# A change to a kernel

A Trainium2 kernel in Tile for eight cores. Each change is traced through the code before it is run; then its result is given, and at the end why.

## The inputs

From the reference program:

~~~python
D_MODEL = 2048
BATCH = 1
SEQ = 256
DEPTH = 1
CHUNK = 64
Q_BLOCK = 128
FOX_HEADS = 8
FOX_HEAD_DIM = 128
DIFF_HEADS = 8
DIFF_QK_DIM = 64
DIFF_HEAD_DIM = 2 * DIFF_QK_DIM
ROPE_DIM = DIFF_QK_DIM // 4
ROPE_THETA = 500000.0
D_FF = 5504
CONV_WIDTH = 3
EPS = 1e-6
NEG_INF = -1e30
FOX_W = FOX_HEADS * FOX_HEAD_DIM
DIFF_W = DIFF_HEADS * DIFF_HEAD_DIM
MIX_W = FOX_W + DIFF_W
IN_COLS = 3 * FOX_W + FOX_HEADS + 3 * DIFF_W
kernel_name = "hybrid_fox_diffattn_convffn"
_drawn_inputs = setup_float32
def setup_float32(seed: int = 0) -> dict:
    key = jax.random.key(0)
    ks = jax.random.split(key, 20)
    f32 = jnp.float32
    nrm = lambda k, shape, s: jax.random.normal(k, shape, f32) * s
    gain = lambda k, shape: 1.0 + 0.02 * jax.random.normal(k, shape, f32)
    return {
        "x": jax.random.normal(ks[0], (BATCH, SEQ, D_MODEL), f32),
        "norm1_g": gain(ks[1], (DEPTH, D_MODEL)),
        "w_in": nrm(ks[2], (DEPTH, D_MODEL, IN_COLS), D_MODEL ** -0.5),
        "b_forget": 3.0 + 0.5 * jax.random.normal(ks[3], (DEPTH, FOX_HEADS), f32),
        "fox_q_g": gain(ks[4], (DEPTH, FOX_HEAD_DIM)),
        "fox_k_g": gain(ks[5], (DEPTH, FOX_HEAD_DIM)),
        "diff_q_g": gain(ks[6], (DEPTH, DIFF_QK_DIM)),
        "diff_k_g": gain(ks[7], (DEPTH, DIFF_QK_DIM)),
        "lam_q1": nrm(ks[8], (DEPTH, DIFF_QK_DIM), 0.1),
        "lam_k1": nrm(ks[9], (DEPTH, DIFF_QK_DIM), 0.1),
        "lam_q2": nrm(ks[10], (DEPTH, DIFF_QK_DIM), 0.1),
        "lam_k2": nrm(ks[11], (DEPTH, DIFF_QK_DIM), 0.1),
        "diff_subln_g": gain(ks[12], (DEPTH, DIFF_HEAD_DIM)),
        "w_out": nrm(ks[13], (DEPTH, MIX_W, D_MODEL), MIX_W ** -0.5),
        "norm2_g": gain(ks[14], (DEPTH, D_MODEL)),
        "w_up": nrm(ks[15], (DEPTH, D_MODEL, 2 * D_FF), D_MODEL ** -0.5),
        "conv_w": nrm(ks[16], (DEPTH, CONV_WIDTH, 2 * D_FF), CONV_WIDTH ** -0.5),
        "conv_b": nrm(ks[17], (DEPTH, 2 * D_FF), 0.02),
        "w_down": nrm(ks[18], (DEPTH, D_FF, D_MODEL), D_FF ** -0.5),
    }
def setup_float32(seed=0):
    import zlib
    import numpy as np
    out = dict(_drawn_inputs(seed))
    spreads = {}
    factors = {'norm1_g': 2.754,
     'fox_q_g': 8.0,
     'fox_k_g': 8.0,
     'diff_q_g': 4.749,
     'diff_k_g': 5.14,
     'lam_k1': 8.0,
     'lam_q2': 8.0,
     'diff_subln_g': 5.8,
     'norm2_g': 4.179,
     'conv_b': 4.385}
    for name, (base, spread) in spreads.items():
        noise = np.random.default_rng([zlib.crc32(name.encode()), seed]).standard_normal(out[name].shape)
        drawn = base * np.exp(spread * noise) if base else spread * noise
        out[name] = __import__('jax').numpy.asarray(drawn.astype(out[name].dtype))
    for name, factor in factors.items():
        out[name] = (out[name] * factor).astype(out[name].dtype)
    return out
def setup_inputs():
    return {k: jnp.asarray(v).astype(jnp.bfloat16) for k, v in setup_float32(0).items()}
~~~

## The kernel

This version passes the check below.

~~~python
import numpy as np
import ml_dtypes
import concourse.bass as bass
from concourse import mybir
F32 = mybir.dt.float32
BF = mybir.dt.bfloat16
HF = mybir.dt.float16
ALU = mybir.AluOpType
ACTF = mybir.ActivationFunctionType
AX = mybir.AxisListType
ET = mybir.EngineType
GROUP = [list(range(8))]
EPS = 1e-6
S8 = ("core_a", "core_b", "hbm")
def input_shard_spec():
    return {
        "w_out": (None, None, S8),
        "w_down": (None, None, S8),
        "norm2_g": (None, S8),
        "norm1_g": (None, S8),
        "x": (None, None, S8),
    }
NF = 48
def _tables():
    cf = np.zeros((2, 128, NF), np.float32)
    cb = np.zeros((2, 128, 256), np.float32)
    p = np.arange(128)
    inv = 500000.0 ** (-np.arange(0, 16, 2, dtype=np.float32) / np.float32(16))
    for t in range(2):
        fox = 1.0 if t == 0 else 0.0
        nm = np.zeros(128) if t == 0 else ((p % 64) < 16).astype(np.float32)
        cf[t, :, 0] = fox
        cf[t, :, 1] = 1 - fox
        cf[t, :, 2] = fox * 128 ** -0.5
        cf[t, :, 3] = (1 - fox) * 64 ** -0.5
        cf[t, :, 4] = 1.0 if t == 0 else (p < 64)
        cf[t, :, 5] = 0.0 if t == 0 else (p >= 64)
        cf[t, :, 6] = (1 / 128 if t == 0 else 1 / 64) ** 0.5
        cf[t, :, 7] = EPS
        cf[t, :, 8] = nm
        cf[t, :, 9] = 1 - nm
        cf[t, :, 10] = -0.5 * (1 - fox)
        cf[t, :, 11] = 1.0
        for b in range(2):
            ang = (p + 128 * b).astype(np.float32)[:, None] * inv[None, :]
            cf[t, :, 16 + 16 * b : 24 + 16 * b] = np.cos(ang) if t else 1.0
            cf[t, :, 24 + 16 * b : 32 + 16 * b] = np.sin(ang) if t else 0.0
        cf[t, :, 12] = -fox
        ok = (p[None, :] <= p[:, None]) if t == 0 else ((p[None, :] // 64) <= (p[:, None] // 64))
        m = np.where(ok, 0.0, -1e30)
        cb[t, :, 0:128] = m
        cb[t, :, 128:256] = -fox * (p[:, None] <= p[None, :])
    return cf, cb.astype(ml_dtypes.bfloat16), np.eye(128, dtype=ml_dtypes.bfloat16), np.eye(128, dtype=np.float16)
def _pb(ap, n):
    return ap[0:1, :].broadcast_to([128, n])
def kernel(tc, ins, outs):
    nc = tc.nc
    V, A, P, T, SP = nc.vector, nc.scalar, nc.gpsimd, nc.tensor, nc.sync
    x, w_in, w_out = ins["x"], ins["w_in"], ins["w_out"]
    w_up, w_down, out = ins["w_up"], ins["w_down"], outs[0]
    cf_np, cb_np, id_np, idh_np = _tables()
    cf_d = nc.inline_tensor(cf_np, name="cfconst")
    cb_d = nc.inline_tensor(cb_np, name="cbconst")
    id_d = nc.inline_tensor(id_np, name="idconst")
    idh_d = nc.inline_tensor(idh_np, name="idhconst")
    def rsq(dst, src, eps, scale=-0.5):
        A.activation(dst, src, ACTF.Ln, bias=eps)
        return A.activation(dst, dst, ACTF.Exp, scale=scale)
    def sync_after(inst, prev):
        tc.add_manual_dep(inst, prev.name, mybir.DependencyInfo(mybir.DependencyClass.Sync, mybir.DependencyReason.DATA), reason="pace")
    with tc.sbuf_pool(name="sb", bufs=1) as sb, tc.tile_pool(name="ps", bufs=2, space=bass.MemoryType.PSUM) as ps:
        def st(shape, dt, name):
            return sb.tile(shape, dt, name=name)
        def pst(shape, dt, tag):
            return ps.tile(shape, dt, tag=tag, name="ps" + tag, bufs={"v": 1, "x": 1}.get(tag, 2))
        ident = st([128, 128], BF, "ident")
        identh = st([128, 128], HF, "identh")
        g1r = st([2, 128], BF, "g1r")
        g2r = st([2, 128], BF, "g2r")
        xo = st([128, 2, 256], BF, "xo")
        SP.dma_start(out=xo[:], in_=x[0].rearrange("(b p) c -> p b c", p=128))
        A.dma_start(out=ident[:], in_=id_d[:, :])
        A.dma_start(out=g1r[:], in_=ins["norm1_g"][0, :].rearrange("(k p) -> k p", p=128))
        A.dma_start(out=identh[:], in_=idh_d[:, :])
        prow = st([1, 640], BF, "prow")
        for nm, o, n in [("fox_q_g", 0, 128), ("fox_k_g", 128, 128), ("diff_q_g", 256, 64), ("diff_k_g", 320, 64)]:
            P.dma_start(out=prow[:, o : o + n], in_=ins[nm][0:1, :])
        wo = st([128, 16, 256], BF, "wo")
        def ldo(c):
            return wo[:, 4 * c : 4 * c + 4], w_out[0, 512 * c : 512 * c + 512, :].rearrange("(k p) c -> p k c", p=128)
        o_, i_ = ldo(0)
        SP.dma_start(out=o_, in_=i_)
        wq = sb.tile([128, 16, 512], BF, name="wq", tag="wq")
        wv = st([128, 16, 256], BF, "wv")
        wz = st([128, 16, 2], BF, "wz")
        cf = st([128, NF], F32, "cf")
        cb = st([128, 256], BF, "cb")
        pid = SP.partition_id()
        ty = pid // 4
        jj = pid % 4
        qoff = ty * 3080 + jj * 256
        goff = pid * 688
        hold = {}
        def wsl(k0, kn, off, n):
            return w_in[0, k0 * 128 : (k0 + kn) * 128, bass.ds(off, n)].rearrange("(k p) c -> p k c", p=128)
        def ldw(k0, kn, j):
            dst = wq[:, k0 : k0 + kn, 256 * j : 256 * j + 256] if j < 2 else wv[:, k0 : k0 + kn, :]
            return SP.dma_start(out=dst, in_=wsl(k0, kn, qoff + 1024 * j, 256))
        sp_order = tc.manual_schedule(engines={ET.SP})
        sp_order.__enter__()
        SP.dma_start(out=cf[:], in_=cf_d[bass.ds(ty, 1), :, :].rearrange("a p f -> (a p) f"))
        ldw(0, 4, 0)
        ldw(0, 4, 1)
        hold["x"] = ldw(4, 4, 0)
        ldw(4, 4, 1)
        for c in range(2, 4):
            ldw(4 * c, 4, 0)
            ldw(4 * c, 4, 1)
        SP.dma_start(out=wz[:], in_=wsl(0, 16, jj * 2 + 3072, 2))
        bfr = st([128, 2], BF, "bfr")
        SP.dma_start(out=bfr[:], in_=_pb(ins["b_forget"][:, bass.ds(jj * 2, 2)], 2))
        ldw(0, 8, 2)
        SP.dma_start(out=cb[:], in_=cb_d[bass.ds(ty, 1), :, :].rearrange("a p f -> (a p) f"))
        ldw(8, 8, 2)
        cvr = st([11, 4, 128], BF, "cvr")
        V.memset(cvr[:], 0.0)
        pace = []
        def paced(out_, in_, depth=3):
            i = SP.dma_start(out=out_, in_=in_)
            if len(pace) >= depth:
                sync_after(_ins(i), _ins(pace[-depth]))
            pace.append(i)
            return i
        for c in range(1, 4):
            paced(*ldo(c))
        wu = st([128, 16, 1376], BF, "wu")
        def ldu(c0, c1):
            for g in range(2):
                for c in range(4):
                    paced(wu[:, 4 * c : 4 * c + 4, 688 * g + c0 : 688 * g + c1],
                          w_up[0, 512 * c : 512 * c + 512, bass.ds(goff + 5504 * g + c0, c1 - c0)].rearrange("(k p) c -> p k c", p=128))
        ldu(0, 256)
        for g in range(2):
            o = goff + 5504 * g
            SP.dma_start(out=cvr[5 * g : 5 * g + 5, 0:3, :], in_=ins["conv_w"][0, :, bass.ds(o, 640)].rearrange("j (i p) -> i j p", p=128))
            SP.dma_start(out=cvr[5 * g : 5 * g + 5, 3, :], in_=ins["conv_b"][0, bass.ds(o, 640)].rearrange("(i p) -> i p", p=128))
            SP.dma_start(out=cvr[10:11, 0:3, 64 * g : 64 * g + 48], in_=ins["conv_w"][0:1, :, bass.ds(o + 640, 48)])
            SP.dma_start(out=cvr[10:11, 3, 64 * g : 64 * g + 48], in_=ins["conv_b"][0:1, bass.ds(o + 640, 48)])
        ldu(256, 512)
        ldu(512, 688)
        wd = st([128, 8, 6, 256], BF, "wd")
        for r in range(8):
            paced(wd[:, r, 0:5], w_down[0, r * 688 : r * 688 + 640, :].rearrange("(k p) c -> p k c", p=128), 2)
        paced(wd[0:48, :, 5, :], w_down[0].rearrange("(r q) c -> q r c", q=688)[640:688], 2)
        sp_order.__exit__(None, None, None)
        subr = st([128, 1], BF, "subr")
        def small_loads(gate):
            def pd(**kw):
                sync_after(_ins(P.dma_start(**kw)), gate)
            for nm, o, n in [("lam_q1", 384, 64), ("lam_k1", 448, 64), ("lam_q2", 512, 64), ("lam_k2", 576, 64)]:
                pd(out=prow[:, o : o + n], in_=ins[nm][0:1, :])
            pd(out=subr[:], in_=ins["diff_subln_g"][0, :].rearrange("(p o) -> p o", o=1))
            pd(out=g2r[:], in_=ins["norm2_g"][0, :].rearrange("(k p) -> k p", p=128))
            P.memset(vb[:, :, :, 0:2], 0.0)
            P.memset(wl[:, :, 48:64], 0.0)
            for b in range(2):
                P.memset(act[b][2][:], 0.0)
        A.preload_act_table_set("natural_log_exp_and_others")
        fl, dl, ffs, dds, m0, m1, ssc, epc, nmc, omc, mhd, one, nfx = (cf[:, i : i + 1] for i in range(13))
        onesb = st([128, 128], BF, "onesb")
        V.memset(onesb[:], 1.0)
        onef = st([1, 1], F32, "onef")
        V.memset(onef[:], 1.0)
        def warm(n):
            w = pst([128, 512], F32, "v")
            for _ in range(n):
                T.matmul(w[:, 0:256], wrm[:, 0:128], wrm[:], start=True, stop=True)
        gt = st([128, 4], F32, "gt")
        wrm = st([128, 256], BF, "wrm")
        V.memset(wrm[:], 0.0)
        junk = st([128, 256], BF, "junk")
        ssp = st([128, 2], F32, "ssp")
        sxa = st([128, 8, 2], F32, "sxa")
        ssx = st([128, 2], F32, "ssx")
        r1 = st([128, 2], F32, "r1")
        epr = st([128, 2], F32, "epr")
        epe = st([128, 1], F32, "epe")
        V.memset(epe[:], EPS)
        cco = st([128, 2], F32, "cco")
        V.memset(cco[:], 1.0)
        xTb = st([128, 8, 2, 2, 128], HF, "xT")
        xTo = st([128, 2, 2, 128], HF, "xTo")
        G = st([128, 2, 128], F32, "G")
        gcol = st([128, 4], F32, "gcol")
        CC = st([128, 2, 2, 16], HF, "CC")
        SS = st([128, 2, 2, 16], HF, "SS")
        Gr = st([128, 2, 16], F32, "Gr")
        gsub = st([128, 1], F32, "gsub")
        U = st([128, 128], F32, "U")
        kT = st([128, 2, 256], HF, "kT")
        vS = st([128, 2, 256], HF, "vS")
        lf = st([128, 2, 2], F32, "lf")
        Ms = [st([128, 8, 2, 128], HF, f"M{b}") for b in range(2)]
        Xs = [[st([128, 8, 128], HF, f"X{b}{h}") for h in range(2)] for b in range(2)]
        x1 = [st([128, 2, 128], HF, f"x1{b}") for b in range(2)]
        R2 = [st([128, 128], F32, f"R2{b}") for b in range(2)]
        vb = st([128, 6, 2, 258], BF, "vb")
        cvf = st([128, 4, 11], F32, "cvf")
        wl = st([128, 16, 112], BF, "wl")
        act = [[st([128, 2, 128], BF, f"act{b}{g}") for g in range(3)] for b in range(2)]
        ATw = sb.tile([128, 4, 8, 2, 128], BF, name="ATw", tag="wq")
        ATx = [st([128, 8, 2, 128], BF, f"ATx{g}") for g in range(2)]
        AT = [[ATw[:, g] for g in range(3)], [ATw[:, 3], ATx[0][:], ATx[1][:]]]
        fs = [st([128, 256], BF, f"fs{b}") for b in range(2)]
        fax = st([128, 2, 2048], BF, "fax")
        def gather(dst, src, stream, pat="R p f -> S p R f"):
            with tc.collective(replica_groups=GROUP, shared_outs=[dst[:]], sems=1, stream=stream) as cc:
                inc = cc.remote_dma_broadcast_einops(dst[:], src, remote_sem=cc.sems[0], repeat=pat)
                cc.wait_inc(cc.sems[0], inc, acquire=[dst[:]])
        def xown(b):
            pt = pst([128, 2, 128], BF, "t")
            for k in range(2):
                T.transpose(pt[:, k], xo[:, b, k * 128 : (k + 1) * 128], ident[:])
            i = V.tensor_tensor(xTo[:, b], pt[:], gt[:, 0:2].unsqueeze(2).broadcast_to([128, 2, 128]), ALU.mult)
            if b:
                gather(xTb, xTo[:], "xt", "R p b h f -> S p R b h f")
            return i
        def ssq():
            for b in range(2):
                A.activation(junk[:], xo[:, b], ACTF.Square, scale=2048 ** -0.5, accum_out=ssp[:, b : b + 1])
            gather(sxa, ssp[:], "ssx")
        def ssqfin():
            V.tensor_reduce(ssx[:], sxa[:].rearrange("p r b -> p b r"), AX.X, ALU.add)
            rsq(r1[:], ssx[:], epe[:])
            V.tensor_scalar(epr[:], ssx[:], EPS, EPS, ALU.add, ALU.mult)
        def xT(b, k):
            return xTb[:, k // 2, b, k % 2]
        qks = [pst([128, 512], F32, "a") for _ in range(2)]
        def qkp(b, k0, k1):
            for k in range(k0, k1):
                T.matmul(qks[b][:], xT(b, k), wq[:, k], start=(k == 0), stop=(k == 15))
        def gains():
            pg = pst([128, 384], F32, "s")
            T.matmul(pg[:], onesb[0:1, :], prow[:, 0:384], start=True, stop=True)
            for j in range(2):
                s_f, s_d = (ffs, dds) if j == 0 else (fl, dl)
                V.tensor_scalar(G[:, j].rearrange("p (a b) -> p a b", a=2), pg[:, 256 + 64 * j : 320 + 64 * j].unsqueeze(1).broadcast_to([128, 2, 64]), s_d, None, ALU.mult)
                V.scalar_tensor_tensor(G[:, j], pg[:, 128 * j : 128 * j + 128], s_f, G[:, j], ALU.mult, ALU.add)
            V.tensor_scalar(Gr[:], G[:, :, 0:16], dl, fl, ALU.mult, ALU.add)
            for b in range(2):
                cs = cf[:, 16 + 16 * b : 24 + 16 * b].unsqueeze(1).broadcast_to([128, 2, 8])
                sn = cf[:, 24 + 16 * b : 32 + 16 * b].unsqueeze(1).broadcast_to([128, 2, 8])
                for hh in range(2):
                    P.tensor_tensor(CC[:, b, :, 8 * hh : 8 * hh + 8], Gr[:, :, 8 * hh : 8 * hh + 8], cs, ALU.mult)
                    P.tensor_tensor(SS[:, b, :, 8 * hh : 8 * hh + 8], Gr[:, :, 8 * hh : 8 * hh + 8], sn, ALU.mult)
        def gains_p():
            P.tensor_copy(out=U[:], in_=cb[:, 128:256])
            P.tensor_scalar(gsub[:], subr[:], 0.8, dl, ALU.mult, ALU.mult)
            P.tensor_scalar(gsub[:], gsub[:], fl, None, ALU.add)
        def gains_col():
            pt = pst([128, 2], F32, "s")
            for j in range(2):
                T.matmul(pt[:, j : j + 1], G[0:1, j], onef[:], start=(j == 0), stop=True, skip_group_check=True)
            V.tensor_scalar(gcol[:, 0:2], pt[:], omc, nmc, ALU.mult, ALU.add)
            V.tensor_scalar(gcol[:, 2:3], gcol[:, 0:1], m0, None, ALU.mult)
            V.tensor_scalar(gcol[:, 3:4], gcol[:, 0:1], m1, None, ALU.mult)
        ls = st([128, 4], F32, "ls")
        lp = st([128, 2, 64], F32, "lp")
        nl = st([128, 1], F32, "nl")
        def lam_a():
            pl = pst([128, 4, 64], F32, "s")
            T.matmul(pl[:], onesb[0:1, :], prow[:, 384:640].rearrange("p (a b) -> p a b", a=4), start=True, stop=True)
            V.tensor_copy(out=lp[:], in_=pl[:, 0:4:2])
            V.tensor_tensor(lp[:], lp[:], pl[:, 1:4:2], ALU.mult)
            V.tensor_reduce(ls[:, 0:2], lp[:], AX.X, ALU.add)
        def lam_b():
            A.activation(ls[:, 2:4], ls[:, 0:2], ACTF.Exp)
        def lam_c():
            V.scalar_tensor_tensor(nl[:], ls[:, 3:4], -0.2, ls[:, 2:3], ALU.add, ALU.subtract)
            V.tensor_scalar(cco[:, 1:2], nl[:], dl, None, ALU.mult)
        class Blk:
            pass
        B_ = [Blk(), Blk()]
        for b in range(2):
            z = B_[b]
            z.sq = st([128, 512], F32, f"sq{b}")
            z.ss = st([128, 8], F32, f"ss{b}")
            z.se = st([128, 8], F32, f"se{b}")
            z.y = st([128, 512], HF, f"y{b}")
            z.t1 = st([128, 2, 4, 16], HF, f"t1{b}")
            z.t2 = st([128, 2, 4, 16], HF, f"t2{b}")
            z.z = st([128, 2], F32, f"z{b}")
            z.za = st([128, 2], F32, f"za{b}")
            z.qm = st([128, 2, 2, 128], HF, f"qm{b}")
            z.pr = st([128, 2, 2, 128 * (b + 1)], HF, f"pr{b}")
            z.mx = st([128, 4], F32, f"mx{b}")
            z.sm = st([128, 4], F32, f"sm{b}")
            z.dg = st([128, 4, 128], HF, f"dg{b}")
            z.aT = st([128, 2, b + 1, 128], HF, f"aT{b}")
            z.so = st([128, 2, 128], BF, f"so{b}")
            z.rs = st([128, 2, 128], F32, f"rs{b}")
            z.mo = st([128, 2, 128], HF, f"mo{b}")
            z.xg = st([128, 2, 128], HF, f"xg{b}")
            z.sx = st([128, 2, 128], BF, f"sx{b}")
            z.srow = st([1, 128], BF, f"srow{b}")
            z.sall = st([1, 8, 128], BF, f"sall{b}")
            z.s = [None, None]
            z.o = [None, None]
            z.xp = [None, None]
        def sqs(b):
            z = B_[b]
            for j in range(2):
                js = slice(256 * j, 256 * j + 256)
                A.activation(z.sq[:, js], qks[b][:, js], ACTF.Square, scale=ssc)
                V.tensor_reduce(z.ss[:, 4 * j : 4 * j + 4], z.sq[:, js].rearrange("p (g d) -> p g d", d=64), AX.X, ALU.add)
            sv, sev = (t[:].rearrange("p (g c) -> p g c", c=2) for t in (z.ss, z.se))
            for c in range(2):
                V.scalar_tensor_tensor(sev[:, :, c], sv[:, :, 1 - c], fl, sv[:, :, c], ALU.mult, ALU.add)
        def ses(b):
            rsq(B_[b].se[:], B_[b].se[:], epr[:, b : b + 1])
        def ynorm(b, part=None):
            z = B_[b]
            if part != 1:
                for j in range(2):
                    js = slice(256 * j, 256 * j + 256)
                    V.tensor_tensor(z.y[:, js].rearrange("p (g d) -> p g d", d=64), qks[b][:, js].rearrange("p (g d) -> p g d", d=64),
                                    z.se[:, 4 * j : 4 * j + 4].unsqueeze(2).broadcast_to([128, 4, 64]), ALU.mult)
            if part != 0:
                yv = z.y[:].rearrange("p (j g d) -> p j g d", j=2, d=64)
                bc = lambda t: t[:, b].unsqueeze(2).broadcast_to([128, 2, 4, 16])
                V.tensor_tensor(z.t1[:], yv[:, :, :, 0:16], bc(CC), ALU.mult)
                V.tensor_tensor(z.t2[:], yv[:, :, :, 0:16], bc(SS), ALU.mult)
                V.tensor_tensor(yv[:, :, :, 0:8], z.t1[:, :, :, 0:8], z.t2[:, :, :, 8:16], ALU.subtract)
                V.tensor_tensor(yv[:, :, :, 8:16], z.t1[:, :, :, 8:16], z.t2[:, :, :, 0:8], ALU.add)
        pvs = [None, None]
        def vp(b, k0, k1):
            if k0 == 0:
                pvs[b] = pst([128, 256], F32, "v")
            for k in range(k0, k1):
                T.matmul(pvs[b][:], xT(b, k), wv[:, k], start=(k == 0), stop=(k == 15))
        def vcopy(b):
            A.activation(vS[:, b], pvs[b][:], ACTF.Copy, scale=r1[:, b : b + 1])
        def zp(b):
            z = B_[b]
            z.pz = pst([128, 2], F32, "x")
            for k in range(16):
                T.matmul(z.pz[:], xT(b, k), wz[:, k], start=(k == 0), stop=(k == 15))
        def zv(b):
            z = B_[b]
            V.scalar_tensor_tensor(z.z[:], z.pz[:], r1[:, b : b + 1], bfr[:], ALU.mult, ALU.add)
            V.scalar_tensor_tensor(z.za[:], z.z[:], -1.0, z.z[:], ALU.mult, ALU.min)
        def za(b):
            z = B_[b]
            A.activation(z.za[:], z.za[:], ACTF.Exp)
            A.activation(z.za[:], z.za[:], ACTF.Ln, bias=one)
        def zf(b):
            z = B_[b]
            V.scalar_tensor_tensor(lf[:, b], z.z[:], 0.0, z.za[:], ALU.min, ALU.subtract)
        def ytr(b):
            z = B_[b]
            z.ptk = pst([128, 2, 128], HF, "t")
            z.ptq = pst([128, 2, 128], HF, "t")
            for i in (2, 3, 0, 1):
                T.transpose((z.ptk if i > 1 else z.ptq)[:, i % 2], z.y[:, i * 128 : (i + 1) * 128], identh[:])
        def qkm(b):
            z = B_[b]
            A.activation(kT[:, :, b * 128 : (b + 1) * 128], z.ptk[:], ACTF.Copy, scale=gcol[:, 1:2])
            V.tensor_scalar(z.qm[:, 0], z.ptq[:], gcol[:, 2:3], None, ALU.mult)
            V.tensor_scalar(z.qm[:, 1], z.ptq[:], gcol[:, 3:4], None, ALU.mult)
        def scores(b, h):
            z = B_[b]
            kn = 128 * (b + 1)
            s = z.s[h] = pst([128, 2, kn], F32, "s")
            T.matmul(s[:, 0, 0:128], lf[:, 0, h : h + 1].broadcast_to([128, 128]), U[:], start=True, stop=False, skip_group_check=True)
            if b:
                T.matmul(s[:, 0, 128:256], lf[:, 0, h : h + 1].broadcast_to([128, 128]), nfx.broadcast_to([128, 128]), start=False, stop=False, skip_group_check=True)
                T.matmul(s[:, 0, 128:256], lf[:, 1, h : h + 1].broadcast_to([128, 128]), U[:], start=False, stop=False, skip_group_check=True)
            for c in range(2):
                T.matmul(s[:, c], z.qm[:, c, h], kT[:, h, 0:kn], start=False, stop=False, skip_group_check=True)
            T.matmul(s[:, :, kn - 128 : kn], ident[:], cb[:, 0:128].unsqueeze(1).broadcast_to([128, 2, 128]), start=False, stop=True, skip_group_check=True)
        def smax(b, h):
            z = B_[b]
            V.tensor_reduce(z.mx[:, 2 * h : 2 * h + 2], z.s[h][:], AX.X, ALU.max, negate=True)
        def sexp(b, h):
            z = B_[b]
            for c in range(2):
                i = 2 * h + c
                A.activation(z.pr[:, h, c], z.s[h][:, c], ACTF.Exp, bias=z.mx[:, i : i + 1], accum_out=z.sm[:, i : i + 1])
        def sdiag(b, h):
            z = B_[b]
            hs = slice(2 * h, 2 * h + 2)
            V.reciprocal(z.sm[:, hs], z.sm[:, hs])
            V.tensor_scalar(z.dg[:, 2 * h], identh[:], z.sm[:, 2 * h : 2 * h + 1], None, ALU.mult)
            V.tensor_scalar(z.dg[:, 2 * h + 1], identh[:], z.sm[:, 2 * h + 1 : 2 * h + 2], cco[:, 1:2], ALU.mult, ALU.mult)
        def pam(b, h):
            z = B_[b]
            z.pa = pst([128, b + 1, 128], F32, "x")
            for kb in range(b + 1):
                for c in range(2):
                    T.matmul(z.pa[:, kb], z.pr[:, h, c, kb * 128 : (kb + 1) * 128], z.dg[:, 2 * h + c], start=(c == 0), stop=(c == 1), skip_group_check=True)
            A.activation(z.aT[:, h], z.pa[:], ACTF.Copy)
        def av(b, h):
            z = B_[b]
            z.o[h] = pst([128, 128], F32, "s")
            for kb in range(b + 1):
                T.matmul(z.o[h][:], vS[:, kb, h * 128 : (h + 1) * 128], z.aT[:, h, kb], start=(kb == 0), stop=(kb == b))
            A.activation(z.so[:, h], z.o[h][:], ACTF.Square, scale=128 ** -0.5)
        def pnm(b, h):
            z = B_[b]
            z.pn = getattr(z, "pn", [None, None])
            z.pn[h] = pst([128, 128], F32, "t")
            T.matmul(z.pn[h][:], onesb[:], z.so[:, h], start=True, stop=True)
            A.activation(z.rs[:, h], z.pn[h][:], ACTF.Ln, bias=epc)
        def pnf(b, h):
            z = B_[b]
            A.activation(z.rs[:, h], z.rs[:, h], ACTF.Exp, scale=mhd)
            V.scalar_tensor_tensor(z.mo[:, h], z.o[h][:], gsub[:], z.rs[:, h], ALU.mult, ALU.mult)
            if h:
                gather(Ms[b], z.mo[:], f"m{b}", "R p h f -> S p R h f")
        def op_half(b, kk, h):
            z = B_[b]
            cs = slice(kk * 128, (kk + 1) * 128)
            if h == 0:
                z.xp[kk] = pst([128, 128], F32, "xs"[kk])
                T.matmul(z.xp[kk][:], xo[:, b, cs], ident[:], start=True, stop=False)
            for r in range(8):
                T.matmul(z.xp[kk][:], wo[:, 2 * r + h, cs], Ms[b][:, r, h], start=False, stop=(h == 1 and r == 7))
        def op_send(b, kk):
            z = B_[b]
            V.tensor_scalar(z.xg[:, kk], z.xp[kk][:], gt[:, 2 + kk : 3 + kk], None, ALU.mult)
            gather(Xs[b][kk], z.xg[:, kk], f"x{b}{kk}")
            A.activation(z.sx[:, kk], z.xp[kk][:], ACTF.Square, scale=2048 ** -0.5)
            A.activation(x1[b][:, kk], z.xp[kk][:], ACTF.Copy)
        def op_sum(b):
            z = B_[b]
            sp_ = pst([1, 128], F32, "t")
            for kk in range(2):
                T.matmul(sp_[:], onesb[:, 0:1], z.sx[:, kk], start=(kk == 0), stop=(kk == 1))
            A.activation(z.srow[:], sp_[:], ACTF.Copy)
            gather(z.sall, z.srow[:], f"s{b}")
        def op_r2(b):
            rp = pst([128, 128], F32, "t")
            for r in range(8):
                T.matmul(rp[:], onesb[0:1, :], B_[b].sall[:, r], start=(r == 0), stop=(r == 7))
            rsq(R2[b][:], rp[:], epc)
        us = {}
        uc = [0]
        def up_mm(b, i, g, j0=0, j1=16):
            key = (b, i)
            if key not in us:
                uc[0] += 1
                us[key] = pst([128, 2, 128], F32, "aav"[uc[0] % 3])
            u = us[key]
            M = 128 if i < 5 else 112
            for j in range(j0, j1):
                k = 2 * (j % 8) + j // 8
                w = wl[:, k] if i == 5 else wu[:, k, 688 * g + i * 128 : 688 * g + i * 128 + 128]
                T.matmul(u[0:M, g], w, Xs[b][j // 8][:, j % 8], start=(j == 0 and g == 0), stop=(j == 15), skip_group_check=True)
        c3s = {}
        def conv(b, i):
            u = us[b, i]
            t0 = 2 + b * 128
            if i < 5:
                V.tensor_tensor(vb[:, i, :, t0 : t0 + 128], u[:], R2[b][:].unsqueeze(1).broadcast_to([128, 2, 128]), ALU.mult)
                parts = [(vb[:, i, g], i + 5 * g, 128) for g in range(2)]
            else:
                V.tensor_tensor(vb[0:112, 5, 0, t0 : t0 + 128], u[0:112, 0], R2[b][0:112], ALU.mult)
                parts = [(vb[0:112, 5, 0], 10, 112)]
            c1s, c2s, c3 = [], [], []
            for src, ci, M in parts:
                c1 = sb.tile([128, 128], F32, name="c1", bufs=4)
                A.activation(c1[0:M], src[:, t0 : t0 + 128], ACTF.Identity, scale=cvf[0:M, 2, ci : ci + 1], bias=cvf[0:M, 3, ci : ci + 1])
                c1s.append(c1)
            flush_mul()
            for (src, ci, M), c1 in zip(parts, c1s):
                c2 = sb.tile([128, 128], F32, name="c2", bufs=4)
                V.scalar_tensor_tensor(c2[0:M], src[:, t0 - 1 : t0 + 127], cvf[0:M, 1, ci : ci + 1], c1[0:M], ALU.mult, ALU.add)
                c2s.append(c2)
            for (src, ci, M), c2 in zip(parts, c2s):
                c = sb.tile([128, 128], BF, name="c3", bufs=16)
                V.scalar_tensor_tensor(c[0:M], src[:, t0 - 2 : t0 + 126], cvf[0:M, 0, ci : ci + 1], c2[0:M], ALU.mult, ALU.add)
                c3.append(c)
            c3s[b, i] = c3
        muls = []
        def flush_mul():
            while muls:
                muls.pop(0)()
        def glu(b, i, send=False):
            dst = act[b][i // 2][:, i % 2]
            sg = sb.tile([128, 128], BF, name="sg", bufs=4)
            if i < 5:
                cg, cv_ = c3s[b, i]
                A.activation(sg[:], cg[:], ACTF.Silu)
                mul = lambda: V.tensor_tensor(dst, sg[:], cv_[:], ALU.mult)
            else:
                (cg,) = c3s[b, i]
                vl = sb.tile([128, 128], BF, name="vl", bufs=2)
                A.activation(sg[0:48], cg[0:48], ACTF.Silu)
                A.activation(vl[0:48], cg[64:112], ACTF.Copy)
                mul = lambda: V.tensor_tensor(dst[0:48], sg[0:48], vl[0:48], ALU.mult)
            def fin():
                mul()
                if send:
                    send_act(b, i // 2)
            muls.append(fin)
        def send_act(b, g):
            gather(AT[b][g], act[b][g][:], f"a{b}{g}", "R p n f -> S p R n f")
        def down(b, gorder):
            halves = [(0, 256)] if b == 0 else [(0, 128), (128, 256)]
            for hi, (c0, c1) in enumerate(halves):
                d = pst([128, c1 - c0], F32, "s")
                for kk in range(c0 // 128, c1 // 128):
                    T.matmul(d[:, kk * 128 - c0 : (kk + 1) * 128 - c0], x1[b][:, kk], identh[:], start=(kk * 128 == c0), stop=False, skip_group_check=True)
                for gi, g in enumerate(gorder):
                    for n in range(2):
                        i = 2 * g + n
                        K = 128 if i < 5 else 48
                        for r in range(8):
                            T.matmul(d[:], AT[b][g][0:K, r, n], wd[0:K, r, i, c0:c1], start=False, stop=(gi == 2 and n == 1 and r == 7), skip_group_check=True)
                V.tensor_copy(out=fs[b][:, c0:c1], in_=d[:])
                fa = fax[:, b].rearrange("p (r f) -> p r f", r=8)
                gather(fa[:, :, c0:c1], fs[b][:, c0:c1], f"f{b}{hi}")
            SP.dma_start(out=out[0, b * 128 : (b + 1) * 128, :], in_=fax[:, b])
        def prep_conv():
            pt = pst([128, 4, 12], BF, "t")
            for j in range(4):
                T.transpose(pt[:, j, 0:11], cvr[:, j], ident[0:11, 0:11])
            V.tensor_copy(out=cvf[:], in_=pt[:, :, 0:11])
        def prep_wl():
            V.tensor_copy(out=wl[:, :, 0:48], in_=wu[:, :, 640:688])
            V.tensor_copy(out=wl[:, :, 64:112], in_=wu[:, :, 1328:1376])
        with tc.manual_schedule(engines={ET.PE, ET.Activation, ET.DVE}):
            warm(8)
            pt = pst([128, 2], BF, "t")
            T.transpose(pt[:], g1r[:], ident[0:2, 0:2])
            V.tensor_copy(out=gt[:, 0:2], in_=pt[:])
            xown(0)
            i = xown(1)
            sync_after(_ins(hold["x"]), _ins(i))
            ssq()
            gains()
            gains_col()
            small_loads(_ins(i))
            gains_p()
            warm(10)
            qkp(0, 0, 4)
            qkp(1, 0, 4)
            qkp(0, 4, 8)
            ssqfin()
            qkp(1, 4, 8)
            qkp(0, 8, 12)
            qkp(1, 8, 12)
            qkp(0, 12, 16)
            sqs(0)
            qkp(1, 12, 16)
            ses(0)
            zp(0)
            ynorm(0, 0)
            zv(0)
            za(0)
            ynorm(0, 1)
            zf(0)
            sqs(1)
            lam_a()
            warm(8)
            ytr(0)
            qkm(0)
            zp(1)
            warm(6)
            scores(0, 0)
            scores(0, 1)
            ses(1)
            smax(0, 0)
            sexp(0, 0)
            vp(0, 0, 16)
            zv(1)
            smax(0, 1)
            lam_b()
            sexp(0, 1)
            lam_c()
            ynorm(1, 0)
            vcopy(0)
            sdiag(0, 0)
            pam(0, 0)
            sdiag(0, 1)
            vp(1, 0, 4)
            pam(0, 1)
            av(0, 0)
            av(0, 1)
            ynorm(1, 1)
            vp(1, 4, 8)
            pnm(0, 0)
            pnm(0, 1)
            pnf(0, 0)
            pnf(0, 1)
            pt = pst([128, 2], BF, "t")
            T.transpose(pt[:], g2r[:], ident[0:2, 0:2])
            V.tensor_copy(out=gt[:, 2:4], in_=pt[:])
            za(1)
            zf(1)
            vp(1, 8, 16)
            ytr(1)
            qkm(1)
            vcopy(1)
            scores(1, 0)
            scores(1, 1)
            smax(1, 0)
            sexp(1, 0)
            smax(1, 1)
            sdiag(1, 0)
            op_half(0, 0, 0)
            op_half(0, 0, 1)
            op_send(0, 0)
            op_half(0, 1, 0)
            op_half(0, 1, 1)
            op_send(0, 1)
            sexp(1, 1)
            pam(1, 0)
            op_sum(0)
            sdiag(1, 1)
            pam(1, 1)
            prep_conv()
            av(1, 0)
            av(1, 1)
            pnm(1, 0)
            pnm(1, 1)
            pnf(1, 0)
            pnf(1, 1)
            up_mm(0, 0, 0)
            op_r2(0)
            up_mm(0, 0, 1)
            conv(0, 0)
            op_half(1, 0, 0)
            op_half(1, 0, 1)
            op_send(1, 0)
            op_half(1, 1, 0)
            op_half(1, 1, 1)
            op_send(1, 1)
            up_mm(0, 1, 0)
            op_sum(1)
            up_mm(0, 1, 1)
            conv(0, 1)
            up_mm(1, 0, 0)
            op_r2(1)
            up_mm(1, 0, 1)
            glu(0, 0)
            glu(0, 1, True)
            conv(1, 0)
            glu(1, 0)
            for b, i in ((1, 1), (0, 2), (0, 3), (1, 2), (1, 3), (0, 5), (0, 4), (1, 5), (1, 4)):
                up_mm(b, i, 0)
                if i < 5:
                    up_mm(b, i, 1)
                conv(b, i)
                glu(b, i, i in (1, 3, 4))
                if (b, i) == (1, 2):
                    prep_wl()
            flush_mul()
            down(0, [0, 1, 2])
            down(1, [0, 1, 2])
def _ins(i):
    return i.ins if hasattr(i, "ins") else i
~~~

## The check

Each version is built for the chip and then run in the instruction-level simulator with its race detector on. The run must end, and the outputs must be finite and agree with the reference within bounds. A version can fail by a data race, a semaphore race, a deadlock, NaN or inf, wrong values, a read of memory that it has not written, or a refusal by the build. The simulator fills memory that was never written with NaN and refuses most reads of bytes that still belong to an earlier tile. Tile gives a tile its slot at its first write; tiles of one tag take their slots in the order in which the code first writes them, while other ready work may be reordered; a deadlock over slots is found when the kernel is built.

## Change 1, to the kernel above

~~~diff
--- before.py
+++ after.py
@@ -21,6 +21,7 @@
         "x": (None, None, S8),
     }
 NF = 48
+GATES = (13, 15, 16)
 def _tables():
     cf = np.zeros((2, 128, NF), np.float32)
     cb = np.zeros((2, 128, 256), np.float32)
@@ -307,12 +308,18 @@
             z.s = [None, None]
             z.o = [None, None]
             z.xp = [None, None]
-        def sqs(b):
+        def sq_act(b):
             z = B_[b]
             for j in range(2):
                 js = slice(256 * j, 256 * j + 256)
                 A.activation(z.sq[:, js], qks[b][:, js], ACTF.Square, scale=ssc)
+        def sq_red(b, j0=0, j1=2):
+            z = B_[b]
+            for j in range(j0, j1):
+                js = slice(256 * j, 256 * j + 256)
                 V.tensor_reduce(z.ss[:, 4 * j : 4 * j + 4], z.sq[:, js].rearrange("p (g d) -> p g d", d=64), AX.X, ALU.add)
+            if j1 < 2:
+                return
             sv, sev = (t[:].rearrange("p (g c) -> p g c", c=2) for t in (z.ss, z.se))
             for c in range(2):
                 V.scalar_tensor_tensor(sev[:, :, c], sv[:, :, 1 - c], fl, sv[:, :, c], ALU.mult, ALU.add)
@@ -364,13 +371,16 @@
                 T.transpose((z.ptk if i > 1 else z.ptq)[:, i % 2], z.y[:, i * 128 : (i + 1) * 128], identh[:])
         def qkm(b):
             z = B_[b]
-            A.activation(kT[:, :, b * 128 : (b + 1) * 128], z.ptk[:], ACTF.Copy, scale=gcol[:, 1:2])
+            if b:
+                V.tensor_scalar(kT[:, :, b * 128 : (b + 1) * 128], z.ptk[:], gcol[:, 1:2], None, ALU.mult)
+            else:
+                A.activation(kT[:, :, b * 128 : (b + 1) * 128], z.ptk[:], ACTF.Copy, scale=gcol[:, 1:2])
             V.tensor_scalar(z.qm[:, 0], z.ptq[:], gcol[:, 2:3], None, ALU.mult)
             V.tensor_scalar(z.qm[:, 1], z.ptq[:], gcol[:, 3:4], None, ALU.mult)
         def scores(b, h):
             z = B_[b]
             kn = 128 * (b + 1)
-            s = z.s[h] = pst([128, 2, kn], F32, "s")
+            s = z.s[h] = pst([128, 2, kn], F32, "sa"[b])
             T.matmul(s[:, 0, 0:128], lf[:, 0, h : h + 1].broadcast_to([128, 128]), U[:], start=True, stop=False, skip_group_check=True)
             if b:
                 T.matmul(s[:, 0, 128:256], lf[:, 0, h : h + 1].broadcast_to([128, 128]), nfx.broadcast_to([128, 128]), start=False, stop=False, skip_group_check=True)
@@ -414,7 +424,9 @@
         def pnf(b, h):
             z = B_[b]
             A.activation(z.rs[:, h], z.rs[:, h], ACTF.Exp, scale=mhd)
-            V.scalar_tensor_tensor(z.mo[:, h], z.o[h][:], gsub[:], z.rs[:, h], ALU.mult, ALU.mult)
+            gate = V.scalar_tensor_tensor(z.mo[:, h], z.o[h][:], gsub[:], z.rs[:, h], ALU.mult, ALU.mult)
+            if h and not b:
+                sync_after(_ins(pace[GATES[0]]), _ins(gate))
             if h:
                 gather(Ms[b], z.mo[:], f"m{b}", "R p h f -> S p R h f")
         def op_half(b, kk, h):
@@ -427,7 +439,9 @@
                 T.matmul(z.xp[kk][:], wo[:, 2 * r + h, cs], Ms[b][:, r, h], start=False, stop=(h == 1 and r == 7))
         def op_send(b, kk):
             z = B_[b]
-            V.tensor_scalar(z.xg[:, kk], z.xp[kk][:], gt[:, 2 + kk : 3 + kk], None, ALU.mult)
+            gate = V.tensor_scalar(z.xg[:, kk], z.xp[kk][:], gt[:, 2 + kk : 3 + kk], None, ALU.mult)
+            if kk and not b:
+                sync_after(_ins(pace[GATES[1]]), _ins(gate))
             gather(Xs[b][kk], z.xg[:, kk], f"x{b}{kk}")
             A.activation(z.sx[:, kk], z.xp[kk][:], ACTF.Square, scale=2048 ** -0.5)
             A.activation(x1[b][:, kk], z.xp[kk][:], ACTF.Copy)
@@ -436,7 +450,9 @@
             sp_ = pst([1, 128], F32, "t")
             for kk in range(2):
                 T.matmul(sp_[:], onesb[:, 0:1], z.sx[:, kk], start=(kk == 0), stop=(kk == 1))
-            A.activation(z.srow[:], sp_[:], ACTF.Copy)
+            gate = A.activation(z.srow[:], sp_[:], ACTF.Copy)
+            if not b:
+                sync_after(_ins(pace[GATES[2]]), _ins(gate))
             gather(z.sall, z.srow[:], f"s{b}")
         def op_r2(b):
             rp = pst([128, 128], F32, "t")
@@ -538,57 +554,61 @@
             i = xown(1)
             sync_after(_ins(hold["x"]), _ins(i))
             ssq()
+            warm(17)
             gains()
-            gains_col()
             small_loads(_ins(i))
             gains_p()
-            warm(10)
+            warm(1)
             qkp(0, 0, 4)
+            ssqfin()
             qkp(1, 0, 4)
+            gains_col()
             qkp(0, 4, 8)
-            ssqfin()
             qkp(1, 4, 8)
             qkp(0, 8, 12)
-            qkp(1, 8, 12)
+            qkp(1, 8, 10)
             qkp(0, 12, 16)
-            sqs(0)
-            qkp(1, 12, 16)
+            sq_act(0)
+            lam_a()
+            lam_b()
+            lam_c()
+            sq_red(0)
+            qkp(1, 10, 16)
+            zp(0)
             ses(0)
-            zp(0)
             ynorm(0, 0)
+            sq_act(1)
             zv(0)
             za(0)
             ynorm(0, 1)
             zf(0)
-            sqs(1)
-            lam_a()
-            warm(8)
+            vp(0, 0, 8)
             ytr(0)
+            sq_red(1, 0, 1)
             qkm(0)
-            zp(1)
-            warm(6)
+            vp(0, 8, 11)
             scores(0, 0)
             scores(0, 1)
+            vp(0, 11, 16)
+            zp(1)
+            sq_red(1, 1, 2)
             ses(1)
             smax(0, 0)
             sexp(0, 0)
-            vp(0, 0, 16)
+            smax(0, 1)
             zv(1)
-            smax(0, 1)
-            lam_b()
             sexp(0, 1)
-            lam_c()
             ynorm(1, 0)
             vcopy(0)
             sdiag(0, 0)
             pam(0, 0)
             sdiag(0, 1)
-            vp(1, 0, 4)
+            vp(1, 0, 2)
             pam(0, 1)
             av(0, 0)
             av(0, 1)
             ynorm(1, 1)
-            vp(1, 4, 8)
+            vp(1, 2, 6)
             pnm(0, 0)
             pnm(0, 1)
             pnf(0, 0)
@@ -598,7 +618,7 @@
             V.tensor_copy(out=gt[:, 2:4], in_=pt[:])
             za(1)
             zf(1)
-            vp(1, 8, 16)
+            vp(1, 6, 16)
             ytr(1)
             qkm(1)
             vcopy(1)
@@ -608,14 +628,14 @@
             sexp(1, 0)
             smax(1, 1)
             sdiag(1, 0)
+            sexp(1, 1)
+            pam(1, 0)
             op_half(0, 0, 0)
             op_half(0, 0, 1)
             op_send(0, 0)
             op_half(0, 1, 0)
             op_half(0, 1, 1)
             op_send(0, 1)
-            sexp(1, 1)
-            pam(1, 0)
             op_sum(0)
             sdiag(1, 1)
             pam(1, 1)
~~~

### Trace

1. The hunks, in order.
 - `GATES = (13, 15, 16)` is a module constant.
 - `sqs` splits into `sq_act` (ACT, `z.sq`) and `sq_red(b, j0, j1)` (DVE, `z.ss`, `z.se`).
 - `qkm(1)` writes `kT[:, :, 128:256]` with DVE instead of ACT.
 - `scores(b, h)` takes its PSUM tile from `"sa"[b]`, so block 1 moves from tag `s` to tag `a`.
 - `pnf`, `op_send` and `op_sum`, for block 0, add sync edges to `pace[13]`, `pace[15]` and `pace[16]`.
 - The PE/ACT/DVE order changes: `warm`, `gains_col`, `ssqfin`, `lam_*`, `zp`, `vp` and `qkp` pieces move. `sexp(1,1)` and `pam(1,0)` move ahead of `op_half(0,0,0)`.

2. `sq_red` coverage. `sq_red(0)` runs j=0,1 and then forms `sev`. `sq_red(1, 0, 1)` runs j=0 and meets `if j1 < 2: return`. `sq_red(1, 1, 2)` runs j=1 and forms `sev` from all 8 columns of `z.ss`. Each of these follows its `sq_act(b)`, and `ses(1)` follows the second piece. No column of `z.se` is left unwritten.

3. Do the split accumulations still cover k=0..15 once each? `qkp(0)`: 0-4, 4-8, 8-12, 12-16. `qkp(1)`: 0-4, 4-8, 8-10, 10-16. `vp(0)`: 0-8, 8-11, 11-16. `vp(1)`: 0-2, 2-6, 6-16. Each has one `start` at k=0 and one `stop` at k=15. `sq_act(0)` follows `qkp(0, 12, 16)`, and `sq_act(1)` follows `qkp(1, 10, 16)`. `pvs[b]` is created only where `k0 == 0`, once per block.

4. Tag `v`, one slot. The order is `warm(8)`, `warm(17)`, `warm(1)`, `pvs[0]`, `pvs[1]`, then `up_mm` tiles. Could a `warm` fall between `vp(0, 0, 8)` and `vcopy(0)` and wait on a slot that cannot free? Both later warms, `warm(8)` and `warm(6)`, are removed, so none does. `pvs[1]` is first written at `vp(1, 0, 2)`, after `vcopy(0)`. `vcopy(1)` precedes `up_mm(0,1)`, the first `v` user of that phase. No cycle.

5. Tag `a`, two slots. The first two tiles are `qks[0]` and `qks[1]`. Then come s(1,0), s(1,1) and the `up_mm` tiles; `uc`=1 gives `"aav"[1]`, which is `a`, `uc`=2 gives `v`, `uc`=3 gives `a`.
 s(1,0) needs `qks[0]` free; its last reader is `ynorm(0, 0)`. s(1,1) needs `qks[1]` free; its last reader is `ynorm(1, 0)`. Both stand before `scores(1, 0)`.
 The `up_mm(0,0)` tile needs s(1,0) free (`smax`, `sexp(1,0)`), and `up_mm(1,0)` needs s(1,1) free (`sexp(1,1)`). Both `sexp` calls precede them.
 The size is 2·256·4 = 2048 bytes, one bank, as for `qks`.

6. Stale `has_written` bits in those banks? `scores(1, h)` begins with `start=True`. By the Trainium skill's PSUM page, `first_mm` clears the whole 2 KiB bank over the quadrants written, here all four. The block 0:128 is then set. Columns 128:256 are first hit by the `nfx` matmul, whose bits are clear, so it overwrites. Later matmuls add. The c=1 half is first hit by the `qm` matmul and overwritten. The old contents of `qks` do not leak in.

7. Tag `s`, two slots, first-write order: `pg`, `gains_col` `pt`, `pl`, s(0,0), s(0,1), o(0,0), o(0,1), xp1(0), o(1,0), o(1,1), xp1(1), `down`.
 `pl` needs `pg` free: its readers are the DVE ops of `gains`, earlier. s(0,0) needs `pt`: the `gcol` op is earlier. s(0,1) needs `pl`: `lam_a`'s DVE ops are earlier. o(0,0) and o(0,1) need `sexp(0,0)` and `sexp(0,1)`, both placed before `av(0, 0)`. xp1(0) needs `pnf(0,0)`. o(1,0) needs `pnf(0,1)`. o(1,1) needs `op_send(0, 1)`. xp1(1) needs `pnf(1,0)`. All are earlier in the fixed order.

8. Tag `x`, one slot: `zp(0)`, `zp(1)`, `pam(0,0)`, `pam(0,1)`, `pam(1,0)`, xp0(0), `pam(1,1)`, xp0(1).
 `zp(1)` needs `zv(0)`, which is before it. `pam(0,0)` needs `zv(1)`: placed after `smax(0, 1)`, before `pam(0, 0)`. xp0(0) needs the `pam(1,0)` ACT copy. On ACT that follows `sexp(1,1)`, which needs `smax(1, 1)`, already past on DVE. `pam(1,1)` needs the three readers in `op_send(0, 0)`. `sdiag(1, 0)` precedes the moved `pam(1, 0)`, so `dg` is written. No cycle.

9. Tag `t` keeps its old sequence. `sp_` of `op_sum(0)` needs `ptk` of block 1, whose reader is now the DVE op of `qkm(1)`, earlier.

10. The new DVE operand: fp16 PSUM input and fp16 SBUF output, both shaped [128, 2, 128], and `gcol[:, 1:2]` as fp32 scalar pointer. The Trainium skill's PSUM page lets VectorE read any dtype at an element-aligned address, and only one input is in PSUM. `gcol` comes from `gains_col`, which is before `qkm(0)`. Legal, and the same product as before.

11. `lam_a` moves up to before `sq_red(0)`. Its operand `prow[:, 384:640]` is loaded by `small_loads`, gated only on the `xown(1)` result. `lam_b` and `lam_c` follow in order, and `cco[:, 1:2]` is written before the first `sdiag`. PE waiting there cannot hold up those loads, since `xown(1)` lies earlier in the order.

12. `ssqfin` now precedes `gains_col` on DVE. It waits for the `ssx` gather, fed by `ssq()` on ACT, which is earlier. `gains_col`'s matmul needs only `G` and `onef`, and its first consumer is `qkm(0)`. `r1` and `epr` are ready before `zv(0)` and `ses(0)`. Closed.

13. Which loads do the gates hold? `pace` indices: `ldo` 0-2, `ldu(0,256)` 3-10, `ldu(256,512)` 11-18, `ldu(512,688)` 19-26, `wd` 27-35. So 13, 15 and 16 are `wu` columns 256:512, and everything behind them on SP waits too. Does any gate need such data?

14. `pnf(0,1)` needs `wq`, `wv`, `wz`, `cb`, `cf`, `bfr`, small loads and `gsub`: all are before index 11 on SP or on other queues. `op_send(0,1)` adds `wo` (0-2), `Ms[0]` and `g2r`. `op_sum(0)` adds `sx` alone. None reads `wu`, `wd` or a later SP load.
 `prep_conv` reads `cvr`, issued before `ldu(256, 512)`. `up_mm(0,0)` and `up_mm(0,1)` use `wu` columns 0:256, indices 3-10. The first use of 256:512 is `up_mm(0,2)`, after all gates.

15. Do gates of increasing index fire in order, since SP is ordered? Index 13 needs the block 0 `mo`, 15 needs `xg(0,1)`, 16 needs `srow(0)`: each follows the last. Each edge also keeps the older `pace[-3]` edge, whose source is earlier on SP.
 Each gate awaits peers' `m0` data at most, and a peer's send depends on its own `mo`, not on gated loads. Which queue issues a gather is not in the printed lines. A gate depends on the gather's arrival, and by the data no dependency path returns to a gated load. Making an earlier-written SP load depend on a later instruction is the form of the `hold["x"]` edge.

16. Weighing. All tag orders close, accumulations are whole, and the new operand is legal. The riskiest access is s(1,0) and s(1,1) in the banks of `qks`, closed by `ynorm(1, 0)` before `scores(1, 0)` and by `sexp(1, 1)` before `up_mm(1, 0, 0)`. The SP gates come next and close on the index count of step 13. The forecast is that the version passes.

Verdict before the run: it passes the check (chance of passing: 88 in 100).

### Result

The version passed the check.

## Why change 1 passed

A near version deadlocked:

~~~text
concourse.bass_interp.DeadlockException: Deadlock detected!
Tile psx_529 (needed by I-530, InstMatmult from kernel.py::408) is waiting for a slot of tag 'x' of pool 'ps' (bufs=1); all of that tag's slots are held by psx_495.
If the tiles on a line above must be live at the same time, raise bufs= for their tag or give some of them another tag.
Core 0, ins I-164, InstDMACopy from kernel.py::130 deadlocked waiting for instruction I-569, InstTensorScalarPtr from kernel.py::425 to complete in instruction I-164
Core 0, ins I-165, InstDMACopy from kernel.py::130 deadlocked waiting for instruction I-164, InstDMACopy from kernel.py::130 to start in instruction I-165
[cut]
~~~

From that version to this one (the hunks that bear on the fault; 2 others are left out):

~~~diff
--- before.py
+++ after.py
@@ -568,35 +570,37 @@
             qkp(0, 12, 16)
             sq_act(0)
+            lam_a()
+            lam_b()
+            lam_c()
             sq_red(0)
             qkp(1, 10, 16)
             zp(0)
             ses(0)
+            ynorm(0, 0)
+            sq_act(1)
             zv(0)
-            ynorm(0, 0)
             za(0)
-            sq_act(1)
+            ynorm(0, 1)
             zf(0)
-            ynorm(0, 1)
-            vp(0, 0, 4)
+            vp(0, 0, 8)
             ytr(0)
-            sq_red(1)
+            sq_red(1, 0, 1)
             qkm(0)
-            ses(1)
-            vp(0, 4, 8)
+            vp(0, 8, 11)
             scores(0, 0)
             scores(0, 1)
-            vp(0, 8, 16)
+            vp(0, 11, 16)
             zp(1)
+            sq_red(1, 1, 2)
+            ses(1)
             smax(0, 0)
             sexp(0, 0)
             smax(0, 1)
+            zv(1)
             sexp(0, 1)
-            lam_a()
             ynorm(1, 0)
             vcopy(0)
             sdiag(0, 0)
             pam(0, 0)
-            lam_b()
-            lam_c()
             sdiag(0, 1)
             vp(1, 0, 2)
@@ -613,5 +617,4 @@
             T.transpose(pt[:], g2r[:], ident[0:2, 0:2])
             V.tensor_copy(out=gt[:, 2:4], in_=pt[:])
-            zv(1)
             za(1)
             zf(1)
~~~

The near version broke at PSUM tag `x`, which has one slot (`"x": 1`). `zp(1)` fills it, and `pam(0, 0)` cannot write its tile until `zv(1)` on DVE has read `z.pz`. The passing version has `zv(1)` after `smax(0, 1)` and before `sdiag(0, 0)` and `pam(0, 0)`.

The near version had `zp(1)` in the same place but `zv(1)` after the `g2r` transpose and the `gt[:, 2:4]` copy. On the fixed DVE order that is behind `pnf(0, 0)` and `pnf(0, 1)`, which need `av(0, h)`, hence `pam(0, h)`, hence the slot. That closes a cycle. The message names tag `x` with `bufs=1`: psx_529 waits and psx_495 holds. They fit the `pam(0, 0)` and `zp(1)` tiles: the message does not name the functions, but by the hunk offsets its line 408 is the `T.matmul` into `z.pa` in `pam`, and `zp(1)` is the tile of that tag before `pam(0, 0)`. I-164 waiting on I-569 is likely the `pace[GATES[0]]` load waiting for the `pnf(0, 1)` gate, a result of the cycle and not its cause.

The order is in the text of the check: tiles of a tag are first written in code order. The message shows the other half: a tile waits while an earlier one still holds the slot, here until its last reader has run. In the kernel before the change, `zv(1)` directly followed `vp(0, 0, 16)`, also ahead of `pam(0, 0)`.

On a chip. No chip run of this version is shown, and a pass in the simulator leaves that open.

The trace in hindsight. Step 8 decided it: "`pam(0,0)` needs `zv(1)`: placed after `smax(0, 1)`, before `pam(0, 0)`". That is exactly what the near version lacked.

Step 15 has one false statement. "Each gate awaits peers' `m0` data at most": the gates also depend on the `xt` gather through `qkp` and the `ssx` gather through `ssqfin`. Both gathers are fed from loads that stand ahead of the gated ones, so the slip is harmless. The step's "each follows the last" holds, though not by data alone: `srow` comes from `z.sx`, taken from `z.xp` and not from `xg`, but Tile keeps two engines' accesses to one PSUM bank of a tile in order, so ACT's read of `z.xp[1]` follows the DVE instruction that is the gate of index 15.

Step 15 also left open which queue issues a gather. The pass settles, for the simulator, that the gates on 13, 15 and 16 close no cycle.

To carry over. When a reorder under a manual schedule moves the reader of a tile in a one-slot PSUM tag, check that it still precedes, on its own engine, every instruction that depends on that tag's next tile.
